# A change to a kernel

A Trainium2 kernel in Tile for eight cores. Each change is traced through the code before it is run; then its result is given, and at the end why.

## The inputs

From the reference program:

~~~python
D_MODEL = 1024
BATCH = 1
SEQ = 128
DEPTH = 1
DEC_BATCH = 1
DEC_SEQ = 512
PAST_LEN = 128
GRID_W = 64
N_HEADS = 6
HEAD_DIM = 64
V_DIM = 2 * HEAD_DIM
ATTN_QK_WIDTH = N_HEADS * 2 * HEAD_DIM
ATTN_V_WIDTH = N_HEADS * V_DIM
N_FOURIER_GROUPS = 4
FOURIER_GROUP_DIM = 64
FOURIER_WIDTH = N_FOURIER_GROUPS * FOURIER_GROUP_DIM
IN_WIDTH = 2 * ATTN_QK_WIDTH + ATTN_V_WIDTH + FOURIER_WIDTH + 2 * D_MODEL
N_EXPERTS = 16
CAPACITY_FACTOR = 2
D_FF = 2816
ROPE_THETA = 10000.0
Q_BLOCK = 128
EPS = 1e-6
SUBLN_EPS = 1e-5
N_MOD = 6
kernel_name = 'hybrid_diffusion_diffattn_fnet_ec'
_drawn_inputs = setup_float32
def setup_float32(seed: int = 0) -> dict:
    key = jax.random.key(0)
    ks = jax.random.split(key, 32)
    f32 = jnp.float32
    nrm = lambda k, shape, s: jax.random.normal(k, shape, f32) * s
    return {
        'x_prompt': nrm(ks[0], (BATCH, SEQ, D_MODEL), 1.0),
        'x_sample': nrm(ks[1], (DEC_BATCH, DEC_SEQ, D_MODEL), 1.0),
        'c': nrm(ks[2], (DEC_BATCH, D_MODEL), 1.0),
        'cache_k': nrm(ks[3], (DEC_BATCH, DEPTH, N_HEADS, PAST_LEN, 2 * HEAD_DIM), 1.0),
        'cache_v': nrm(ks[4], (DEC_BATCH, DEPTH, N_HEADS, PAST_LEN, V_DIM), 1.0),
        'c_ctx': nrm(ks[5], (D_MODEL,), 1.0),
        'w_mod': nrm(ks[6], (DEPTH, D_MODEL, N_MOD * D_MODEL), 0.5 * D_MODEL ** -0.5),
        'b_mod': nrm(ks[7], (DEPTH, N_MOD * D_MODEL), 0.02),
        'g_pre_mix': 1.0 + nrm(ks[8], (DEPTH, D_MODEL), 0.02),
        'g_post_mix': 1.0 + nrm(ks[9], (DEPTH, D_MODEL), 0.02),
        'g_pre_ffn': 1.0 + nrm(ks[10], (DEPTH, D_MODEL), 0.02),
        'g_post_ffn': 1.0 + nrm(ks[11], (DEPTH, D_MODEL), 0.02),
        'w_in': nrm(ks[12], (DEPTH, D_MODEL, IN_WIDTH), D_MODEL ** -0.5),
        'lam_q1': nrm(ks[13], (DEPTH, HEAD_DIM), 0.1),
        'lam_k1': nrm(ks[14], (DEPTH, HEAD_DIM), 0.1),
        'lam_q2': nrm(ks[15], (DEPTH, HEAD_DIM), 0.1),
        'lam_k2': nrm(ks[16], (DEPTH, HEAD_DIM), 0.1),
        'g_subln': 1.0 + nrm(ks[17], (DEPTH, V_DIM), 0.02),
        'w_proj_attn': nrm(ks[18], (DEPTH, ATTN_V_WIDTH, D_MODEL), ATTN_V_WIDTH ** -0.5),
        'w_proj_fourier': nrm(ks[19], (DEPTH, FOURIER_WIDTH, D_MODEL), FOURIER_WIDTH ** -0.5),
        'w_out': nrm(ks[20], (DEPTH, D_MODEL, D_MODEL), D_MODEL ** -0.5),
        'w_router': nrm(ks[21], (DEPTH, D_MODEL, N_EXPERTS), D_MODEL ** -0.5),
        'w_gate': nrm(ks[22], (DEPTH, N_EXPERTS, D_MODEL, D_FF), D_MODEL ** -0.5),
        'w_up': nrm(ks[23], (DEPTH, N_EXPERTS, D_MODEL, D_FF), D_MODEL ** -0.5),
        'w_down': nrm(ks[24], (DEPTH, N_EXPERTS, D_FF, D_MODEL), D_FF ** -0.5),
    }
def setup_float32(seed=0):
    import zlib
    import numpy as np
    out = dict(_drawn_inputs(seed))
    spreads = {}
    factors = {'g_post_ffn': 8.0, 'lam_k1': 2.902, 'lam_k2': 2.874, 'g_subln': 3.295}
    for name, (base, spread) in spreads.items():
        noise = np.random.default_rng([zlib.crc32(name.encode()), seed]).standard_normal(out[name].shape)
        drawn = base * np.exp(spread * noise) if base else spread * noise
        out[name] = __import__('jax').numpy.asarray(drawn.astype(out[name].dtype))
    for name, factor in factors.items():
        out[name] = (out[name] * factor).astype(out[name].dtype)
    return out
def setup_inputs():
    return {k: jnp.asarray(v).astype(jnp.bfloat16) for k, v in setup_float32(0).items()}
~~~

## The kernel

This version passes the check below. Parts that the changes do not touch are left out, as marked.

~~~python
import numpy as np
import concourse.bass as bass
from concourse import mybir
C8 = ("core_a", "core_b", "hbm")
F32 = mybir.dt.float32
BF = mybir.dt.bfloat16
ACT = mybir.ActivationFunctionType
ALU = mybir.AluOpType
AX = mybir.AxisListType
GROUPS = [list(range(8))]
NF = 2816
def input_shard_spec():
    e = (None, C8, None, None)
    return {"w_gate": e, "w_up": e, "w_down": e, "w_mod": (None, None, C8), "b_mod": (None, C8)}
def _tables():
    import ml_dtypes
    bf = ml_dtypes.bfloat16
    p = np.arange(128)
    ident = np.eye(128)
    swap = np.zeros((128, 128))
    for dst in range(128):
        i = dst % 32
        if i < 16:
# ... lines 24 to 36 stand in the diff
    d64 = np.concatenate([np.kron(np.eye(2), np.cos(a64)) * sc, np.kron(np.eye(2), -np.sin(a64)) * sc], 1)
    tt = (4 * np.arange(128)[None, :] + np.arange(4)[:, None]).reshape(-1)
    ang = 2 * np.pi * ((p[:, None] * tt[None, :]) % 512) / 512
    f = np.concatenate([np.cos(ang), np.sin(ang), -np.cos(ang), d64], 1)
# ... lines 41 to 57 stand in the diff
        return T.matmul(out, lhsT, rhs, start=start, stop=stop, skip_group_check=True)
    def hl(hi, lo, src, eng=None):
        S.copy(hi, src)
        V.tensor_tensor(lo, src, hi, ALU.subtract)
    wg, wu, wd = ins["w_gate"], ins["w_up"], ins["w_down"]
    last_w = []
    def wdma(out, in_):
        i = SY.dma_start(out=out, in_=in_)
# ... lines 66 to 69 left out
        last_w.append(i)
        return i
    import contextlib
    st = contextlib.ExitStack()
    with st:
        keep = st.enter_context(tc.sbuf_pool(name="keep", bufs=1))
        psum_st = contextlib.ExitStack()
        psum = psum_st.enter_context(tc.psum_pool(name="psum", bufs=1))
        big = st.enter_context(tc.sbuf_pool(name="big", bufs=1))
        KB = 1024
        class Zone:
            def __init__(self, lo, hi):
                self.pos, self.hi = int((lo - 26) * KB), int((hi - 26) * KB)
            def tile(self, shape, dt, name, bufs=1):
                n = int(np.prod(shape[1:])) * (4 if dt == F32 else 2)
                n = (n + 31) // 32 * 32
                off = self.pos
                self.pos += n * bufs
                assert self.pos <= self.hi, (name, self.pos, self.hi)
                if bufs == 1:
                    return big.tile(shape, dt, name=name, offset=off)
                return lambda i: big.tile(shape, dt, name=f"{name}{i}", offset=off + (i % bufs) * n)
        nbank = [0]
        def bank(name, dt=F32, b=None):
            if b is None:
                b = nbank[0] % 8
                nbank[0] += 1
            return psum.tile([128, 512 if dt == F32 else 1024], dt, name=name, tag=f"ps{b}")
        NS = 39
        slots = []
        loaded = [0]
        units = {}
        order = []
        for e in range(2):
            for u in range(11):
                order += [(e, 0, u), (e, 1, u)]
            order += [(e, 2, u) for u in range(11)]
        def free_zone(lo, hi):
            a = lo
            while a + 4 <= hi + 1e-6:
                slots.append(int((a - 26) * KB))
                a += 4
        def load(n):
            for _ in range(n):
                i = loaded[0]
                if i >= len(order):
                    return
                e, wch, u = order[i]
                t = big.tile([128, 2048], BF, name=f"w{i}", offset=slots[i] if i < NS else slots[i - NS])
                if wch == 2:
                    v = t[:].rearrange("p (a d) -> p a d", a=2)
                    wdma(v, wd[0, e, u * 256:(u + 1) * 256, :].rearrange("(p a) d -> p a d", a=2))
                else:
                    v = t[:].rearrange("p (k f) -> p k f", k=8)
                    w = wg if wch == 0 else wu
                    wdma(v, w[0, e, :, u * 256:(u + 1) * 256].rearrange("(k p) f -> p k f", p=128))
# ... lines 126 to 137 stand in the diff
        mall = keep.tile([128, 48, 2], F32, name="mall")
        a1x = keep.tile([128, 8, 80], F32, name="a1x")
        a2x = keep.tile([128, 8, 80], F32, name="a2x")
        g2x = keep.tile([128, 8, 80], F32, name="g2x")
        s2x = keep.tile([128, 8, 80], F32, name="s2x")
# ... lines 143 to 149 stand in the diff
        hpool = Zone(49, 89)
        xpool = Zone(99, 131)
        att = Zone(99, 131)
        four = Zone(131, 171)
        wpo = Zone(171, 203)
        gpay = mix.tile([128, 8, 2, 80], F32, name="gpay")
        grec = mix.tile([128, 8, 2, 80], F32, name="grec")
        opay = mix.tile([128, 8, 2, 80], BF, name="opay")
        orec = mix.tile([128, 8, 2, 80], BF, name="orec")
        kvp = mix.tile([128, 2, 128], BF, name="kvp")
        kvr = mix.tile([128, 8, 2, 128], BF, name="kvr")
        man_st = contextlib.ExitStack()
        man_st.enter_context(tc.manual_schedule(engines={mybir.EngineType.PE, mybir.EngineType.DVE, mybir.EngineType.Activation, mybir.EngineType.SP}))
        vrc = keep.tile([22, 128], BF, name="vrc")
        SY.dma_start(out=vrc[0:8, :], in_=ins["c"][0].rearrange("(k p) -> k p", p=128))
        SY.dma_start(out=vrc[16:22, :], in_=ins["b_mod"][0].rearrange("(k p) -> k p", p=128))
        S.dma_start(out=vrc[8:16, :], in_=ins["c_ctx"].rearrange("(k p) -> k p", p=128))
        wm = xpool.tile([128, 8, 768], BF, name="wm")
        wmsrc = ins["w_mod"][0].rearrange("(k p) f -> p k f", p=128)
        SY.dma_start(out=wm[:, 0:4], in_=wmsrc[:, 0:4])
        S.dma_start(out=wm[:, 4:8], in_=wmsrc[:, 4:8])
        xt = xpool.tile([128, 5, 1024], BF, name="xt")
        xsrc = ins["x_sample"][0].rearrange("(i p) d -> p i d", p=128)
        SY.dma_start(out=xt[:, 0:2], in_=xsrc[:, 0:2])
        SY.dma_start(out=xt[:, 2:4], in_=xsrc[:, 2:4])
        SY.dma_start(out=xt[:, 4], in_=ins["x_prompt"][0])
        G.memset(idb[:], 0.0)
        G.affine_select(idb[:], idb[:], [[-1, 128]], ALU.not_equal, 1.0, base=0, channel_multiplier=1)
# ... lines 178 to 181 left out
        G.dma_start(out=vrow[38:39, :], in_=ins["g_subln"][0:1, :])
# ... lines 183 to 185 left out
        win = hpool.tile([128, 5, 8, 128], BF, name="win")
# ... lines 187 to 209 left out
        mready = V.scalar_tensor_tensor(mloc[:], mloc[:], 0.5, cnd[:, 16:22].unsqueeze(2).broadcast_to([128, 6, 2]), ALU.mult, ALU.add)
        with tc.collective(replica_groups=GROUPS, shared_outs=[mall[:]], sems=1) as cc:
            cc.remote_dma_broadcast_einops(
                mall[:].rearrange("p (r c) s -> p r (c s)", r=8), mloc[:].rearrange("p c s -> p (c s)"), remote_sem=cc.sems[0], repeat="R p f -> S p R f"
            )
            cc.wait_inc(cc.sems[0], 16, acquire=[mall[:]])
# ... lines 216 to 219 left out
        after(win_load(1, 768), mready)
        win_load(2, 1536)
        ck = mix.tile([128, 128], BF, name="ck")
# ... lines 223 to 230 stand in the diff
        vhi = att.tile([128, 6, 128], BF, name="vhi")
        vlo = att.tile([128, 6, 128], BF, name="vlo")
        cb = four.tile([128, 2, 1792], BF, name="cb")
        SY.dma_start(out=cb[:], in_=d_cb[:, :].rearrange("p (a f) -> p a f", a=2))
        lamr = mix.tile([128, 4, 64], BF, name="lamr")
        for j, nm in enumerate(["lam_q1", "lam_k1", "lam_q2", "lam_k2"]):
            G.dma_start(out=lamr[:, j, :], in_=ins[nm][0:1, :].broadcast_to([128, 64]))
        wpa = wpo.tile([128, 6, 1024], BF, name="wpa")
        wpf = wpo.tile([128, 2, 1024], BF, name="wpf")
        wo = wpo.tile([128, 8, 1024], BF, name="wo")
        SY.dma_start(out=wpa[:], in_=ins["w_proj_attn"][0].rearrange("(k p) f -> p k f", p=128))
        SY.dma_start(out=wpf[:], in_=ins["w_proj_fourier"][0].rearrange("(k p) f -> p k f", p=128))
        SY.dma_start(out=wo[:], in_=ins["w_out"][0].rearrange("(k p) f -> p k f", p=128))
        xo = mix.tile([80, 1024], BF, name="xo")
# ... lines 245 to 250 stand in the diff
            return mall[:, 8 * i:8 * i + 8, :]
        def gv(j):
            return vT[:, 8 * j:8 * j + 8]
# ... lines 254 to 256 left out
        for i in range(5):
            pb = bank("pxt", BF, 4 + i % 4)
            for k in range(8):
                T.transpose(pb[:, k * 128:(k + 1) * 128], xt[:, i, k * 128:(k + 1) * 128], idb[:])
            V.tensor_copy(xT[:, :, i * 128:(i + 1) * 128], pb[:].rearrange("p (a b) -> p a b", a=8))
            S.activation(junk[:], xt[:, i], ACT.Square, accum_out=ss[:, i:i + 1])
        pv2 = bank("pv2", BF, 1)
# ... lines 264 to 284 left out
        khi = att.tile([128, 768], BF, name="khi")
# ... lines 286 to 337 left out
        SY.dma_start(out=vhi[:, 0, :], in_=ins["cache_v"][0, 0, bass.ds(head, 1)].rearrange("o t d -> (o t) d"))
# ... lines 339 to 342 left out
        def gate_mm(j, b0, b1, k0, k1):
            gb[j] = b0, b1
            for k in range(k0, k1):
                for hx in (hhi, hlo):
                    f = k == 0 and hx is hhi
                    l = k == 7 and hx is hlo
                    mm(b0, win[:, 3 + j, k], hx[:, k, 0:512], f, l)
                    mm(b1[:, 0:128], win[:, 3 + j, k], hx[:, k, 512:640], f, l)
                    if hx is hhi:
                        mm(b1[:, 128:132], win[:, 3 + j, k], shm[:, k].rearrange("p s h -> p (s h)"), False, k == 7)
        def gate_fin(j):
            ge = gef_
            b0, b1 = gb[j]
            V.reduce_sum(zb[:, 3 + j], b1[:, 128:132].rearrange("p (s h) -> p s h", s=2), axis=AX.X)
            V.tensor_scalar(zb[:, 3 + j], zb[:, 3 + j], 0.5, None, ALU.mult)
            V.tensor_tensor(ge[:, 0:512], b0, rstb[:, 0:512], ALU.mult)
            V.tensor_tensor(ge[:, 512:640], b1[:, 0:128], rstb[:, 512:640], ALU.mult)
            S.activation(gpay[:, :, j, 0:64], ge[:, 0:512].rearrange("p (s t) -> p s t", s=8), ACT.Tanh, scale=0.5, bias=zb[:, 3 + j, 0:1])
            S.activation(gpay[:, :, j, 64:80], ge[:, 512:640].rearrange("p (s t) -> p s t", s=8), ACT.Tanh, scale=0.5, bias=zb[:, 3 + j, 1:2])
        V.reduce_sum(zb[:, 0:3], bsh[:, 0:12].rearrange("p (j s h) -> p j s h", j=3, s=2), axis=AX.X)
        for j, src in enumerate((bq, bk)):
# ... lines 364 to 393 left out
        pfn = att.tile([128, 2, 640], F32, name="p", bufs=2)
        mxf = att.tile([128, 12], F32, name="mx", bufs=5)
        ahf = att.tile([128, 640], BF, name="ah", bufs=2)
        alf = att.tile([128, 640], BF, name="al", bufs=2)
        sqf = att.tile([128, 128], F32, name="sq", bufs=2)
        on = att.tile([128, 5, 128], F32, name="on")
        gate_fin(0)
        psum_st.close()
        att_st = contextlib.ExitStack()
        apsum = att_st.enter_context(tc.psum_pool(name="apsum", bufs=1))
        pts, mxs, sbk, ptb, ahs = {}, {}, {}, {}, {}
        def nkeys(qi):
            return 128 if qi == 4 else 640
        def s_mm(qi):
            qs = slice(qi * 128, qi * 128 + 128)
            sbk[qi] = bs = [apsum.tile([128, 1024], F32, name="bs", tag=f"s{c}") for c in range(2)]
            mxs[qi] = mxf(qi)
            for c in range(2):
                rr = slice(64 * c, 64 * c + 64)
                b, kk = (bs[c][:, 384:512], slice(640, 768)) if qi == 4 else (bs[c][:, 512:1024], slice(128, 640))
                mm(b, qhi[rr, qs], khi[rr, kk], True, False)
                if qi < 4:
                    o = bs[c][:, 384:512]
                    mm(o, qhi[rr, qs], khi[rr, 0:128], True, False)
                    mm(o, qlo[rr, qs], khi[rr, 0:128], False, True)
                mm(b, qlo[rr, qs], khi[rr, kk], False, False)
                mm(b, qhi[rr, qs], klo[rr, kk], False, True)
        def s_max(qi):
            mx, bs, nk = mxs[qi], sbk[qi], nkeys(qi)
# ... lines 423 to 432 stand in the diff
            V.reciprocal(mx[:, 10:12], mx[:, 8:10])
            V.scalar_tensor_tensor(mx[:, 9:10], mx[:, 11:12], lam[:, 2:3], mx[:, 8:9], ALU.mult, ALU.mult)
            V.scalar_tensor_tensor(p[:, 0, 0:nk], p[:, 1, 0:nk], mx[:, 9:10], p[:, 0, 0:nk], ALU.mult, ALU.add)
        def a_tr(qi):
            p, nt = pts[qi], nkeys(qi) // 128
# ... lines 438 to 444 stand in the diff
        def a_lo(qi):
            ah, al = ahs[qi]
            nk = nkeys(qi)
            V.tensor_tensor(al[:, 0:nk], ptb[qi][:, 0:nk], ah[:, 0:nk], ALU.subtract)
        pos = {}
        def a_av(qi):
            ah, al = ahs[qi]
            po = pos[qi] = apsum.tile([128, 512], F32, name="po", tag="po")
            seq = []
            for t in range(nkeys(qi) // 128):
                vt = 5 if qi == 4 else t
                a = slice(t * 128, (t + 1) * 128)
                seq.append((ah[:, a], vhi[:, vt]))
                if vt > 0:
                    seq.append((ah[:, a], vlo[:, vt]))
                seq.append((al[:, a], vhi[:, vt]))
# ... lines 461 to 467 stand in the diff
        def a_fin(qi):
            mx = mxs[qi]
            V.tensor_scalar(on[:, qi], pos[qi][:, 0:128], mx[:, 10:11], mx[:, 1:2], ALU.mult, ALU.mult)
# ... lines 471 to 473 left out
        def dmm(out, terms):
            seq = []
            for idx, toff, r in terms:
                rh = cb[:, 0, 0:1536].rearrange("p (a t) -> p a t", a=3)[:, toff:toff + 2, r * 128:(r + 1) * 128]
                rl = cb[:, 1, 0:1536].rearrange("p (a t) -> p a t", a=3)[:, toff:toff + 2, r * 128:(r + 1) * 128]
                h_, l_ = (vhi[:, 5], vlo[:, 5]) if idx == 5 else (bh[:, idx], bl[:, idx])
# ... lines 480 to 495 left out
        def fft_b(r):
            terms = [[(0, 0, 0)], [(2, 0, 1), (4, 1, 1)], [(1, 0, 2)], [(2, 0, 3), (3, 1, 3)], [(5, 0, 0)]][r]
            o = apsum.tile([128, 512], F32, name="pf", tag="pf")[:, 0:256].rearrange("p (a u) -> p a u", a=2)
# ... lines 499 to 506 left out
            return lambda: V.scalar_tensor_tensor(dstl, o, w, dsth, ALU.mult, ALU.subtract)
        def fft_c(t0, n):
            o = apsum.tile([128, 512], F32, name="pf", tag="pf")[:, 0:n]
            sl = slice(t0, t0 + n)
            seq = []
            for a in range(2):
                cs = slice(1536 + a * 128, 1536 + a * 128 + 128)
                seq += [(cb[:, 0, cs], xh[:, a, sl]), (cb[:, 1, cs], xh[:, a, sl]), (cb[:, 0, cs], xl[:, a, sl])]
            for m, (l, r) in enumerate(seq):
# ... lines 516 to 530 stand in the diff
                f = pieces.pop(0)()
                if f is not None:
                    late.append(f)
        late = []
# ... lines 535 to 573 stand in the diff
            V.scalar_tensor_tensor(pay[:, sl], pt[:, 0:n * 128], gsub[:], fmm[:, sl], ALU.mult, ALU.add)
        for sl, d0, w in ((slice(0, 512), 0, 64), (slice(512, 640), 64, 16)):
# ... lines 576 to 606 stand in the diff
            T.transpose(pxo[:, k * 80:(k + 1) * 80], xo[:, k * 128:(k + 1) * 128], idb[0:80, 0:80])
        V.tensor_copy(xTo[:], pxo[:, 0:640].rearrange("p (k t) -> p k t", k=8))
        tb = keep.tile([128, 8, 2, 3], F32, name="tb")
        V.tensor_tensor(tb[:, :, :, 0], mod(2), gv(1).unsqueeze(2).broadcast_to([128, 8, 2]), ALU.mult)
        V.tensor_tensor(tb[:, :, :, 1], mod(5), gv(3).unsqueeze(2).broadcast_to([128, 8, 2]), ALU.mult)
        V.tensor_scalar(tb[:, :, :, 2], mod(4), 1.0, None, ALU.add)
# ... lines 613 to 632 stand in the diff
                dt_ = hf * 4 + d4
                ds_ = slice(dt_ * 128, dt_ * 128 + 128)
                o = slice(d4 * 80, d4 * 80 + 80)
                for e in range(6):
                    for a in range(2):
                        mm(pa[:, o], wpa[:, e, ds_], orec[:, e, a], e == 0 and a == 0, e == 5 and a == 1)
# ... lines 639 to 782 stand in the diff
        ye = [fp.tile([80, 1024], BF, name=f"ye{e}") for e in range(2)]
        hidf = fp.tile([128, 22, 80], BF, name="hid", bufs=2)
        sgf = fp.tile([128, 480], F32, name="sg", bufs=2)
        groups = [(0, 6), (6, 12), (12, 18), (18, 22)]
        nsg = 0
        for e in range(2):
            hid = hidf(e)
            for j0, j1 in groups:
                n = (j1 - j0) * 80
                bg, bu = bank("bg"), bank("bu")
# ... lines 793 to 824 left out
        with tc.collective(replica_groups=GROUPS, shared_outs=[cr[:]], sems=1) as cc:
            cc.remote_dma_broadcast_einops(cr[:], cp[:].rearrange("p s k t -> p s (k t)"), remote_sem=cc.sems[0], rearrange="R p S f -> S p R f")
            cc.wait_inc(cc.sems[0], 16, acquire=[cr[:]])
        y2 = fp.tile([128, 8, 80], F32, name="y2")
        y2q = fp.tile([128, 8, 80], F32, name="y2q")
        for hf in range(2):
# ... lines 831 to 833 left out
            h4 = slice(hf * 4, hf * 4 + 4)
# ... lines 835 to 846 left out
        for hf in range(2):
            ph = bank("phf")
# ... lines 849 to 852 left out
        with tc.collective(replica_groups=GROUPS, shared_outs=[fin[:]], sems=1) as cc:
            cc.remote_dma_broadcast_einops(fin[:], fr[:], remote_sem=cc.sems[0], repeat="R p f -> S p R f")
            cc.wait_inc(cc.sems[0], 16, acquire=[fin[:]])
        SY.dma_start(out=outs[1][0].rearrange("(r p) d -> p r d", r=8), in_=fin[0:64])
        S.dma_start(out=outs[0][0].rearrange("(r p) d -> p r d", r=8), in_=fin[64:80])
~~~

## The check

Each version is built for the chip and then run in the instruction-level simulator with its race detector on. The run must end, and the outputs must be finite and agree with the reference within bounds. A version can fail by a data race, a semaphore race, a deadlock, NaN or inf, wrong values, a read of memory that it has not written, or a refusal by the build. The simulator fills memory that was never written with NaN and refuses most reads of bytes that still belong to an earlier tile. Tile gives a tile its slot at its first write; tiles of one tag take their slots in the order in which the code first writes them, while other ready work may be reordered; a deadlock over slots is found when the kernel is built.

## Change 1, to the kernel above

~~~diff
--- before.py
+++ after.py
@@ -24,13 +24,11 @@
             swap[dst + 16, dst] = -1.0
         else:
             swap[dst - 16, dst] = 1.0
-    i2 = np.zeros((128, 64))
-    i2[p, p % 64] = 1.0
     fr = 10000.0 ** (-(p % 16) / 16.0)
     isrow = (p % 64) < 32
     t = np.arange(512)
     ar = fr[:, None] * np.where(isrow[:, None], (t // 64)[None, :], (t % 64)[None, :])
-    consta = np.concatenate([ident, swap, i2, np.cos(ar), np.sin(ar)], 1).astype(np.float32)
+    consta = np.concatenate([swap, np.cos(ar), np.sin(ar)], 1).astype(np.float32)
     q = np.arange(64)
     a64 = 2 * np.pi * ((q[:, None] * q[None, :]) % 64) / 64
     sc = 1.0 / np.sqrt(512 * 64)
@@ -41,17 +39,23 @@
     fh = f.astype(np.float32).astype(bf)
     fl = (f - fh.astype(np.float64)).astype(bf)
     constb = np.concatenate([fh, fl], 1)
+    rr = p // 16
+    wl = rr[None, :] > rr[:, None]
+    wm_ = p[None, :] >= p[:, None]
+    wn = rr[None, :] >= rr[:, None]
+    win = (np.concatenate([wl, wl, wl, wm_, wn, wn, wn], 1) * 1e-37).astype(bf)
     msk = np.zeros((8, 128, 2), np.float32)
     msk[:6, :, 0] = 1.0
     msk[6:, :, 1] = 1.0
-    return consta, constb, msk
+    return consta, constb, msk, win
 def kernel(tc, ins, outs):
     nc = tc.nc
     V, S, G, T, SY = nc.vector, nc.scalar, nc.gpsimd, nc.tensor, nc.sync
-    consta, constb, msk = _tables()
+    consta, constb, msk, winc = _tables()
     d_ca = nc.inline_tensor(consta, name="consta")
     d_cb = nc.inline_tensor(constb, name="constb")
     d_msk = nc.inline_tensor(msk, name="mskt")
+    d_win = nc.inline_tensor(winc, name="winc")
     pid = SY.partition_id()
     head = pid % 6
     def mm(out, lhsT, rhs, start, stop):
@@ -126,12 +130,10 @@
                 units[e, wch, u] = v
                 loaded[0] += 1
         ident = keep.tile([128, 128], F32, name="identf")
-        i2 = keep.tile([128, 64], F32, name="i2")
         idb = keep.tile([128, 128], BF, name="idb")
         ones = keep.tile([128, 128], F32, name="ones")
-        bd = keep.tile([128, 128], F32, name="bd")
-        win_t = keep.tile([128, 960], BF, name="wint")
-        winp = keep.tile([128, 128], BF, name="winp")
+        wint = keep.tile([128, 896], BF, name="wint")
+        dum = keep.tile([128, 1], F32, name="dum")
         iota = keep.tile([128, 64], F32, name="iota")
         msks = keep.tile([128, 2], F32, name="msks")
         vT = keep.tile([128, 64], F32, name="vT")
@@ -143,7 +145,6 @@
         xTo = keep.tile([128, 8, 80], F32, name="xTo")
         epsb = keep.tile([128, 1], F32, name="epsb")
         wr = keep.tile([128, 8, 16], BF, name="wr")
-        wrf = keep.tile([128, 8, 16], F32, name="wrf")
         lam = keep.tile([128, 4], F32, name="lam")
         nhalf = keep.tile([128, 5], F32, name="nhalf")
         mix = Zone(26, 49)
@@ -223,8 +224,8 @@
         SY.dma_start(out=ck[:], in_=ins["cache_k"][0, 0, bass.ds(head, 1)].rearrange("o t d -> (o t) d"))
         ca = four.tile([128, consta.shape[1]], F32, name="ca")
         SY.dma_start(out=ca[:], in_=d_ca[:, :])
-        swap = ca[:, 128:256]
-        rCf, rSf = ca[:, 320:832], ca[:, 832:1344]
+        swap = ca[:, 0:128]
+        rCf, rSf = ca[:, 128:640], ca[:, 640:1152]
         win_load(3, 2560)
         win_load(4, 3584)
         SY.dma_start(out=msks[:], in_=d_msk[bass.ds(pid, 1)].rearrange("o p t -> (o p) t"))
@@ -245,6 +246,7 @@
         SY.dma_start(out=xo[0:64], in_=ins["x_sample"][0, bass.ds(pid * 64, 64)])
         SY.dma_start(out=xo[64:80], in_=ins["x_prompt"][0, bass.ds(pid * 16, 16)])
         SY.dma_start(out=wr[:], in_=ins["w_router"][0].rearrange("(k p) e -> p k e", p=128))
+        SY.dma_start(out=wint[:], in_=d_win[:, :])
         free_zone(89, 99)
         load(2)
         def mod(i):
@@ -423,10 +425,12 @@
             for c in range(2):
                 V.reduce_max(mx[:, c:c + 1], bs[c][:, 384:384 + nk], axis=AX.X)
                 V.tensor_scalar(mx[:, 4 + c:5 + c], mx[:, c:c + 1], -0.125, None, ALU.mult)
-        def s_exp(qi):
+        def s_exp(qi, c):
             mx, bs, nk = mxs[qi], sbk[qi], nkeys(qi)
-            p = pts[qi] = pfn(qi)
-            for c in range(2):
+            if c == 0:
+                pts[qi] = pfn(pos_[qi])
+            p = pts[qi]
+            if True:
                 S.activation(p[:, c, 0:nk], bs[c][:, 384:384 + nk], ACT.Exp, scale=0.125, bias=mx[:, 4 + c:5 + c], accum_out=mx[:, 8 + c:9 + c])
         def s_mix(qi):
             mx, p, nk = mxs[qi], pts[qi], nkeys(qi)
@@ -438,7 +442,7 @@
             pt = ptb[qi] = apsum.tile([128, 1024], F32, name="pt", tag="pt")
             for t in range(nt):
                 T.transpose(pt[:, t * 128:(t + 1) * 128], p[:, 0, t * 128:(t + 1) * 128], ident[:])
-            ahs[qi] = ahf(qi), alf(qi)
+            ahs[qi] = ahf(pos_[qi]), alf(pos_[qi])
         def a_hi(qi):
             nk = nkeys(qi)
             S.copy(ahs[qi][0][:, 0:nk], ptb[qi][:, 0:nk])
@@ -461,7 +465,7 @@
             for n, (l, r) in enumerate(seq):
                 mm(po[:, 0:128], l, r, n == 0, n == len(seq) - 1)
             mx = mxs[qi]
-            sq = sqf(qi)
+            sq = sqf(pos_[qi])
             S.activation(sq[:], po[:, 0:128], ACT.Square, scale=mx[:, 10:11], accum_out=mx[:, 0:1])
             G.tensor_scalar(mx[:, 1:2], mx[:, 0:1], 1.0 / 128, 1e-5, ALU.mult, ALU.add)
             G.tensor_tensor(mx[:, 1:2], mx[:, 1:2], nhalf[:, 0:1], ALU.pow)
@@ -516,15 +520,14 @@
                 mm(o, l, r, m == 0, m == 5)
             S.activation(fmm[:, sl], o, ACT.Copy, scale=msks[:, 1:2])
         fft_a()
+        seq_ = [0, 4, 1, 2, 3]
+        pos_ = {q: n for n, q in enumerate(seq_)}
         s_mm(0)
         s_max(0)
-        s_exp(0)
-        gt = apsum.tile([128, 1024], F32, name="gt", tag="pt")
-        gate_mm(1, gt[:, 0:512], gt[:, 512:1024], 0, 5)
-        s_mm(1)
-        gate_mm(1, gt[:, 0:512], gt[:, 512:1024], 5, 8)
+        s_exp(0, 0)
+        s_exp(0, 1)
+        s_mm(4)
         s_mix(0)
-        gate_fin(1)
         pieces = [lambda r=r: fft_b(r) for r in range(5)] + [lambda a=a: fft_c(*a) for a in ((0, 256), (256, 256), (512, 128))]
         def piece():
             if pieces:
@@ -535,39 +538,43 @@
         def flush():
             while late:
                 late.pop(0)()
-        for i in range(5):
-            if i < 4:
-                s_max(i + 1)
-                s_exp(i + 1)
+        for n, i in enumerate(seq_):
+            nx = seq_[n + 1] if n < 4 else None
+            if nx is not None:
+                s_max(nx)
+                s_exp(nx, 0)
             flush()
             a_tr(i)
-            if 0 < i < 4:
+            a_hi(i)
+            if nx is not None:
+                s_exp(nx, 1)
+            a_lo(i)
+            if n < 4:
                 piece()
-            if i < 3:
-                s_mm(i + 2)
-            a_hi(i)
-            a_lo(i)
-            if i > 0:
-                a_fin(i - 1)
+            if n < 3:
+                s_mm(seq_[n + 2])
+            if n == 4:
+                gate_mm(1, gt[:, 0:512], gt[:, 512:1024], 3, 5)
+            a_av(i)
+            if n > 0:
+                a_fin(seq_[n - 1])
             flush()
-            if i < 4:
-                s_mix(i + 1)
-            a_av(i)
-            piece()
+            if nx is not None:
+                s_mix(nx)
+            if n < 4:
+                piece()
+            if n == 3:
+                gt = apsum.tile([128, 1024], F32, name="gt", tag="s0")
+                gate_mm(1, gt[:, 0:512], gt[:, 512:1024], 0, 3)
+        gate_mm(1, gt[:, 0:512], gt[:, 512:1024], 5, 8)
         flush()
-        a_fin(4)
-        att_st.close()
-        psum = st.enter_context(tc.psum_pool(name="psum2", bufs=1))
-        pk = bank("pk", BF, 1)
-        T.transpose(pk[:, 0:128], khi[:, 640:768], idb[:])
-        S.copy(kvp[:, 0], pk[:, 0:128])
-        G.tensor_copy(kvp[:, 1], vhi[:, 5])
+        a_fin(seq_[4])
         free_zone(49, 89)
         gsub = keep.tile([128, 1], F32, name="gsub")
         V.tensor_scalar(gsub[:], vT[:, 38:39], 1.0 - (0.8 - 0.6 * float(np.exp(0.0))), msks[:, 0:1], ALU.mult, ALU.mult)
         pay = four.tile([128, 640], F32, name="pay")
         for i0, n in ((0, 4), (4, 1)):
-            pt = bank("pot", F32, 6 + i0 // 4)
+            pt = apsum.tile([128, 1024], F32, name="pot", tag="pt") if n == 4 else apsum.tile([128, 512], F32, name="pot", tag="pf")
             for i in range(n):
                 T.transpose(pt[:, i * 128:(i + 1) * 128], on[:, i0 + i], ident[:])
             sl = slice(i0 * 128, (i0 + n) * 128)
@@ -576,31 +583,25 @@
             hi = opay[:, :, 0, d0:d0 + w]
             lo = opay[:, :, 1, d0:d0 + w]
             hl(hi, lo, pay[:, sl].rearrange("p (s t) -> p s t", s=8))
-        with tc.collective(replica_groups=GROUPS, shared_outs=[grec[:], orec[:], kvr[:]], sems=3) as cc:
+        gate_fin(1)
+        S.activation(dum[:], ones[:, 0:1], ACT.Sqrt)
+        att_st.close()
+        psum = st.enter_context(tc.psum_pool(name="psum2", bufs=1))
+        pk = psum.tile([128, 1024], BF, name="pk", tag="ps1")
+        T.transpose(pk[:, 0:128], khi[:, 640:768], idb[:])
+        S.copy(kvp[:, 0], pk[:, 0:128])
+        G.tensor_copy(kvp[:, 1], vhi[:, 5])
+        with tc.collective(replica_groups=GROUPS, shared_outs=[grec[:], orec[:]], sems=2) as cc:
             cc.remote_dma_broadcast_einops(
                 grec[:].rearrange("p s a t -> p s (a t)"), gpay[:].rearrange("p s a t -> p s (a t)"), remote_sem=cc.sems[0], rearrange="R p S f -> S p R f"
             )
             cc.wait_inc(cc.sems[0], 16, acquire=[grec[:]])
             cc.remote_dma_broadcast_einops(
-                kvr[:].rearrange("p s a t -> p s (a t)"), kvp[:].rearrange("p a t -> p (a t)"), remote_sem=cc.sems[1], repeat="R p f -> S p R f"
+                orec[:].rearrange("p s a t -> p s (a t)"), opay[:].rearrange("p s a t -> p s (a t)"), remote_sem=cc.sems[1], rearrange="R p S f -> S p R f"
             )
-            cc.wait_inc(cc.sems[1], 16, acquire=[kvr[:]])
-            cc.remote_dma_broadcast_einops(
-                orec[:].rearrange("p s a t -> p s (a t)"), opay[:].rearrange("p s a t -> p s (a t)"), remote_sem=cc.sems[2], rearrange="R p S f -> S p R f"
-            )
-            cc.wait_inc(cc.sems[2], 16, acquire=[orec[:]])
-        G.memset(bd[:], 0.0)
-        G.memset(bd[0:64, 0:64], 1.0)
-        G.memset(bd[64:128, 64:128], 1.0)
+            cc.wait_inc(cc.sems[1], 16, acquire=[orec[:]])
         G.memset(epsb[:], 1e-6)
-        G.memset(win_t[:], 1e-37)
-        for hh in range(2):
-            G.affine_select(win_t[64 * hh:64 * hh + 64, :], win_t[64 * hh:64 * hh + 64, :], [[1, 960]], ALU.is_ge, 0.0, base=-448, channel_multiplier=-1)
-        G.memset(winp[:], 1e-37)
-        G.affine_select(winp[:], winp[:], [[1, 128]], ALU.is_ge, 0.0, base=0, channel_multiplier=-1)
         G.iota(iota[:], [[1, 64]], base=0, channel_multiplier=0, allow_small_or_imprecise_dtypes=True)
-        G.tensor_copy(wrf[:], wr[:])
-        G.tensor_copy(i2[:], ca[:, 256:320])
         man_st.close()
         pxo = bank("pxo", BF)
         for k in range(8):
@@ -613,20 +614,17 @@
         V.tensor_tensor(tb[:, :, :, 2], tb[:, :, :, 2], gv(2).unsqueeze(2).broadcast_to([128, 8, 2]), ALU.mult)
         for s, sl in ((0, slice(0, 64)), (1, slice(64, 80))):
             w = sl.stop - sl.start
-            for dst, src in ((a1x, tb[:, :, s, 0]), (a2x, tb[:, :, s, 1]), (g2x, tb[:, :, s, 2]), (s2x, mod(3)[:, :, s])):
+            for dst, src in ((a1x, tb[:, :, s, 0]), (g2x, tb[:, :, s, 2]), (s2x, mod(3)[:, :, s]), (a2x, tb[:, :, s, 1])):
                 G.tensor_copy(dst[:, :, sl], src.unsqueeze(2).broadcast_to([128, 8, w]))
-        for h in range(6):
-            SY.dma_start(out=outs[2][0, 0, h], in_=kvr[:, h, 0])
-            SY.dma_start(out=outs[3][0, 0, h], in_=kvr[:, h, 1])
         free_zone(131, 171)
         free_zone(115, 131)
         load(24)
         tok = Zone(99, 115)
         tok2 = Zone(171, 204)
         mgh = tok.tile([128, 8, 80], BF, name="mgh")
-        taf = tok.tile([128, 4, 80], F32, name="ta", bufs=1)
-        tff = tok.tile([128, 4, 80], F32, name="tf", bufs=1)
         mgl = tok.tile([128, 8, 80], BF, name="mgl")
+        ta = tok.tile([128, 4, 80], F32, name="ta")
+        tf = tok.tile([128, 4, 80], F32, name="tf")
         for hf in range(2):
             pa, pf = bank("pa"), bank("pfb")
             for d4 in range(4):
@@ -639,144 +637,137 @@
                 for e in range(2):
                     for a in range(2):
                         mm(pf[:, o], wpf[:, e, ds_], orec[:, 6 + e, a], e == 0 and a == 0, e == 1 and a == 1)
-            ta, tf = taf, tff
             h4 = slice(hf * 4, hf * 4 + 4)
             V.scalar_tensor_tensor(ta[:], grec[:, h4, 0], 1.0, pa[:, 0:320].rearrange("p (k t) -> p k t", k=4), ALU.add, ALU.mult)
             V.scalar_tensor_tensor(tf[:], grec[:, h4, 1], 1.0, pf[:, 0:320].rearrange("p (k t) -> p k t", k=4), ALU.add, ALU.mult)
             V.tensor_tensor(ta[:], ta[:], tf[:], ALU.add)
             S.activation(mgh[:, h4], ta[:], ACT.Copy, scale=0.5)
             V.scalar_tensor_tensor(mgl[:, h4], ta[:], 0.5, mgh[:, h4], ALU.mult, ALU.subtract)
-        yT = tok.tile([128, 8, 80], F32, name="yT")
+        ya = tok.tile([128, 8, 80], F32, name="ya")
         ysq = tok.tile([128, 8, 80], F32, name="ysq")
-        for hf in range(2):
-            py = bank("py")
-            for e4 in range(4):
-                es = slice((hf * 4 + e4) * 128, (hf * 4 + e4 + 1) * 128)
-                o = slice(e4 * 80, e4 * 80 + 80)
-                for k in range(8):
-                    mm(py[:, o], wo[:, k, es], mgh[:, k], k == 0, False)
-                    mm(py[:, o], wo[:, k, es], mgl[:, k], False, k == 7)
-            h4 = slice(hf * 4, hf * 4 + 4)
-            v = py[:, 0:320].rearrange("p (k t) -> p k t", k=4)
-            S.activation(ysq[:, h4], v, ACT.Square)
-            V.tensor_copy(yT[:, h4], v)
-        def norm_rstd(sqt, name):
+        pys = [bank("py"), bank("py")]
+        for k in range(8):
+            for e in range(8):
+                o = pys[e // 4][:, (e % 4) * 80:(e % 4) * 80 + 80]
+                mm(o, wo[:, k, e * 128:(e + 1) * 128], mgh[:, k], k == 0 and e % 4 == 0, False)
+                mm(o, wo[:, k, e * 128:(e + 1) * 128], mgl[:, k], False, k == 7)
+        def tt2(out, in0, in1, op):
+            V.tensor_tensor(out[:, 0:5], in0[:, 0:5], in1[:, 0:5], op)
+            G.tensor_tensor(out[:, 5:8], in0[:, 5:8], in1[:, 5:8], op)
+        def norm_rstd(name):
             b = bank("pn")
             for k in range(8):
-                mm(b[:, 0:80], ones[:], sqt[:, k], k == 0, k == 7)
+                mm(b[:, 0:80], ones[:], ysq[:, k], k == 0, k == 7)
             r = tok.tile([128, 80], F32, name=name)
             S.activation(r[:], b[:, 0:80], ACT.Sqrt, scale=1.0 / 1024, bias=epsb[:])
             V.reciprocal(r[:], r[:])
             return r[:].unsqueeze(1).broadcast_to([128, 8, 80])
+        for hf in range(2):
+            h4 = slice(hf * 4, hf * 4 + 4)
+            v = pys[hf][:, 0:320].rearrange("p (k t) -> p k t", k=4)
+            S.activation(ysq[:, h4], v, ACT.Square)
+            V.tensor_tensor(ya[:, h4], v, a1x[:, h4], ALU.mult)
+        r1 = norm_rstd("r1")
         x1 = keep.tile([128, 8, 80], F32, name="x1")
-        r1 = norm_rstd(ysq, "r1")
-        V.tensor_tensor(yT[:], yT[:], r1, ALU.mult)
-        V.tensor_tensor(yT[:], yT[:], a1x[:], ALU.mult)
-        V.tensor_tensor(x1[:], xTo[:], yT[:], ALU.add)
-        S.activation(ysq[:], x1[:], ACT.Square)
-        r2 = norm_rstd(ysq, "r2")
-        h2 = tok.tile([128, 8, 80], F32, name="h2")
-        V.tensor_tensor(h2[:], x1[:], r2, ALU.mult)
-        V.tensor_tensor(h2[:], h2[:], g2x[:], ALU.mult)
-        V.tensor_tensor(h2[:], h2[:], s2x[:], ALU.add)
+        tt2(ya, ya, r1, ALU.mult)
+        tt2(x1, xTo, ya, ALU.add)
+        S.activation(ysq[:, 0:5], x1[:, 0:5], ACT.Square)
+        S.activation(ysq[:, 5:8], x1[:, 5:8], ACT.Square)
+        tt2(ya, x1, g2x, ALU.mult)
+        r2 = norm_rstd("r2")
+        S.activation(dum[:], epsb[:], ACT.Exp)
+        h2b = tok.tile([128, 8, 80], BF, name="h2b")
+        h2l = tok.tile([128, 8, 80], BF, name="h2l")
+        tt2(ya, ya, r2, ALU.mult)
+        tt2(ya, ya, s2x, ALU.add)
+        for ks in (slice(0, 5), slice(5, 8)):
+            S.copy(h2b[:, ks], ya[:, ks])
+        tt2(h2l, ya, h2b, ALU.subtract)
         free_zone(26, 46)
         load(5)
-        h2d = tok2.tile([128, 8, 128], F32, name="h2d")
-        G.tensor_copy(h2d[:, :, 0:64], h2[:, :, 0:64])
-        G.tensor_copy(h2d[:, :, 64:128], h2[:, :, 0:64])
+        h2r = tok2.tile([80, 1024], BF, name="h2r")
+        ph = bank("ph", BF)
+        for k in range(8):
+            T.transpose(ph[0:80, k * 128:(k + 1) * 128], h2b[:, k], idb[:])
         pl = bank("pl")
-        for k in range(8):
-            mm(pl[:, 0:16], h2d[:, k], wrf[:, k], k == 0, k == 7)
-        pl2 = bank("pl2")
-        for k in range(8):
-            mm(pl2[0:16, 0:16], h2[:, k, 64:80], wrf[:, k], k == 0, k == 7)
-        apay = keep.tile([128, 8], F32, name="apay")
-        appay = keep.tile([16, 8, 2], F32, name="appay")
-        for src, np_ in ((pl, 128), (pl2, 16)):
-            sm = keep.tile([128, 2], F32, name=f"sm{np_}")
-            ex = keep.tile([128, 16], F32, name=f"ex{np_}")
-            V.reduce_max(sm[0:np_, 0:1], src[0:np_, 0:16], axis=AX.X, negate=True)
-            S.activation(ex[0:np_], src[0:np_, 0:16], ACT.Exp, bias=sm[0:np_, 0:1], accum_out=sm[0:np_, 1:2])
-            V.reciprocal(sm[0:np_, 1:2], sm[0:np_, 1:2])
-            if np_ == 128:
-                ev = ex[:].rearrange("p (s e) -> p s e", e=2)
-                V.tensor_scalar(apay[0:64], ev[0:64, :, 0], sm[0:64, 1:2], None, ALU.mult)
-                V.tensor_scalar(apay[64:128], ev[64:128, :, 1], sm[64:128, 1:2], None, ALU.mult)
-            else:
-                V.tensor_scalar(appay[:].rearrange("p s e -> p (s e)"), ex[0:16], sm[0:16, 1:2], None, ALU.mult)
-        h2r = tok2.tile([80, 1024], BF, name="h2r")
-        for hf in range(2):
-            ph = bank("ph")
-            for k4 in range(4):
-                T.transpose(ph[0:80, k4 * 128:(k4 + 1) * 128], h2[:, hf * 4 + k4], ident[:])
-            S.copy(h2r[:, hf * 512:(hf + 1) * 512], ph[0:80, :])
-        a1 = keep.tile([128, 8], F32, name="a1")
-        apr = keep.tile([128, 2], F32, name="apr")
-        h2s = tok2.tile([64, 8, 1024], BF, name="h2s")
-        h2p = tok2.tile([128, 1024], BF, name="h2p")
-        with tc.collective(replica_groups=GROUPS, shared_outs=[a1[:], apr[:], h2s[:], h2p[:]], sems=4) as cc:
-            cc.remote_dma_broadcast_einops(a1[:].unsqueeze(2), apay[:].unsqueeze(2), remote_sem=cc.sems[0], rearrange="R p S f -> S p R f")
+        for a, hx in enumerate((h2b, h2l)):
+            for k in range(8):
+                mm(pl[0:80, 0:16], hx[:, k], wr[:, k], a == 0 and k == 0, a == 1 and k == 7)
+        sm = keep.tile([80, 2], F32, name="sm")
+        ex = keep.tile([80, 16], F32, name="ex")
+        apay = keep.tile([80, 16], F32, name="apay")
+        V.reduce_max(sm[:, 0:1], pl[0:80, 0:16], axis=AX.X, negate=True)
+        S.activation(ex[:], pl[0:80, 0:16], ACT.Exp, bias=sm[:, 0:1], accum_out=sm[:, 1:2])
+        V.reciprocal(sm[:, 1:2], sm[:, 1:2])
+        V.tensor_scalar(apay[:], ex[:], sm[:, 1:2], None, ALU.mult)
+        S.copy(h2r[:, 0:512], ph[0:80, 0:512])
+        V.tensor_copy(h2r[:, 512:1024], ph[0:80, 512:1024])
+        S.activation(dum[:], epsb[:], ACT.Silu)
+        a1 = keep.tile([128, 5, 2], F32, name="a1")
+        h2g = tok2.tile([128, 5, 1024], BF, name="h2g")
+        with tc.collective(replica_groups=GROUPS, shared_outs=[a1[:], h2g[:], kvr[:]], sems=3) as cc:
+            cc.remote_dma_broadcast_einops(
+                a1[:], apay[:].rearrange("p (s e) -> p s e", e=2), remote_sem=cc.sems[0], rearrange="R (g p) S e -> S (R p) g e", sizes={"p": 16}
+            )
             cc.wait_inc(cc.sems[0], 16, acquire=[a1[:]])
-            cc.remote_dma_broadcast_einops(apr[:], appay[:], remote_sem=cc.sems[1], rearrange="R p S e -> S (R p) e")
-            cc.wait_inc(cc.sems[1], 16, acquire=[apr[:]])
-            cc.remote_dma_broadcast_einops(h2s[:], h2r[0:64, :], remote_sem=cc.sems[2], repeat="R p f -> S p R f")
-            cc.wait_inc(cc.sems[2], 16, acquire=[h2s[:]])
-            cc.remote_dma_broadcast_einops(h2p[:], h2r[64:80, :], remote_sem=cc.sems[3], repeat="R p f -> S (R p) f")
-            cc.wait_inc(cc.sems[3], 16, acquire=[h2p[:]])
+            cc.remote_dma_broadcast_einops(h2g[:], h2r[:], remote_sem=cc.sems[1], repeat="R (g p) f -> S (R p) g f", sizes={"p": 16})
+            cc.wait_inc(cc.sems[1], 16, acquire=[h2g[:]])
+            cc.remote_dma_broadcast_einops(
+                kvr[:].rearrange("p s a t -> p s (a t)"), kvp[:].rearrange("p a t -> p (a t)"), remote_sem=cc.sems[2], repeat="R p f -> S p R f"
+            )
+            cc.wait_inc(cc.sems[2], 16, acquire=[kvr[:]])
         xe = keep.tile([128, 8, 2, 80], BF, name="xe")
         pg = [keep.tile([80, 8, 80], BF, name=f"pg{e}") for e in range(2)]
-        rd = tok.tile([128, 8, 64], F32, name="rd")
-        V.tensor_tensor(rd[:], i2[:].unsqueeze(1).broadcast_to([128, 8, 64]), a1[:].unsqueeze(2).broadcast_to([128, 8, 64]), ALU.mult)
-        prow = bank("prow")
-        mm(prow[:], bd[:], rd[:].rearrange("p a b -> p (a b)"), True, True)
-        rank = keep.tile([128, 8], F32, name="rank")
+        rank = keep.tile([128, 5, 2], F32, name="rank")
         jk = tok2.tile([128, 512], BF, name="jk")
-        for r in range(8):
-            V.scalar_tensor_tensor(jk[:], prow[:], a1[:, r:r + 1], win_t[:, 448 - 64 * r:960 - 64 * r], ALU.subtract, ALU.is_ge, accum_out=rank[:, r:r + 1])
-        rdp = tok2.tile([128, 2, 128], F32, name="rdp")
-        V.tensor_tensor(rdp[:], ident[:].unsqueeze(1).broadcast_to([128, 2, 128]), apr[:].unsqueeze(2).broadcast_to([128, 2, 128]), ALU.mult)
-        prp = bank("prp")
-        mm(prp[:, 0:256], ones[:], rdp[:].rearrange("p a b -> p (a b)"), True, True)
-        rankp = keep.tile([128, 2], F32, name="rankp")
+        rd = tok2.tile([128, 2, 5, 128], F32, name="rd")
+        prows = []
         for e in range(2):
-            V.scalar_tensor_tensor(jk[:, 0:128], prp[:, e * 128:(e + 1) * 128], apr[:, e:e + 1], winp[:], ALU.subtract, ALU.is_ge, accum_out=rankp[:, e:e + 1])
-        oh = tok2.tile([64, 8, 2, 64], BF, name="oh")
+            idv = ident[:].unsqueeze(1).broadcast_to([128, 5, 128])
+            V.tensor_tensor(rd[:, e], idv, a1[:, :, e].unsqueeze(2).broadcast_to([128, 5, 128]), ALU.mult)
+            pr = bank("prow"), bank("prp")
+            mm(pr[0][:], ones[:], rd[:, e, 0:4].rearrange("p a b -> p (a b)"), True, True)
+            mm(pr[1][:, 0:128], ones[:], rd[:, e, 4], True, True)
+            prows.append(pr)
+        oh = tok2.tile([128, 4, 2, 64], BF, name="oh")
         ohp = tok2.tile([128, 2, 16], BF, name="ohp")
         for e in range(2):
-            ps = slice(64 * e, 64 * e + 64)
-            V.tensor_tensor(oh[:, :, e], iota[ps].unsqueeze(1).broadcast_to([64, 8, 64]), rank[ps].unsqueeze(2).broadcast_to([64, 8, 64]), ALU.is_equal)
-        V.tensor_tensor(ohp[:], iota[:, 0:16].unsqueeze(1).broadcast_to([128, 2, 16]), rankp[:].unsqueeze(2).broadcast_to([128, 2, 16]), ALU.is_equal)
+            for g in range(4):
+                V.scalar_tensor_tensor(jk[:], prows[e][0][:], a1[:, g, e:e + 1], wint[:, (3 - g) * 128:(3 - g) * 128 + 512], ALU.subtract, ALU.is_ge, accum_out=rank[:, g, e:e + 1])
+            V.scalar_tensor_tensor(jk[:, 0:128], prows[e][1][:, 0:128], a1[:, 4, e:e + 1], wint[:, 384:512], ALU.subtract, ALU.is_ge, accum_out=rank[:, 4, e:e + 1])
+            V.tensor_tensor(oh[:, :, e], iota[:].unsqueeze(1).broadcast_to([128, 4, 64]), rank[:, 0:4, e].unsqueeze(2).broadcast_to([128, 4, 64]), ALU.is_equal)
+        V.tensor_tensor(ohp[:], iota[:, 0:16].unsqueeze(1).broadcast_to([128, 2, 16]), rank[:, 4].unsqueeze(2).broadcast_to([128, 2, 16]), ALU.is_equal)
         for hf in range(2):
             pxe = bank("pxe")
             for k4 in range(4):
                 ks = slice((hf * 4 + k4) * 128, (hf * 4 + k4 + 1) * 128)
-                for r in range(8):
-                    mm(pxe[:, k4 * 128:(k4 + 1) * 128], h2s[:, r, ks], oh[:, r].rearrange("p e s -> p (e s)"), r == 0, r == 7)
+                for g in range(4):
+                    mm(pxe[:, k4 * 128:(k4 + 1) * 128], h2g[:, g, ks], oh[:, g].rearrange("p e s -> p (e s)"), g == 0, g == 3)
             pv4 = pxe[:].rearrange("p (k e s) -> p k e s", k=4, e=2)
             for e in range(2):
                 (S.copy if e else V.tensor_copy)(xe[:, hf * 4:hf * 4 + 4, e, 0:64], pv4[:, :, e])
         pxp = bank("pxp")
         for k in range(8):
-            mm(pxp[:, k * 32:k * 32 + 32], h2p[:, k * 128:(k + 1) * 128], ohp[:].rearrange("p e s -> p (e s)"), True, True)
+            mm(pxp[:, k * 32:k * 32 + 32], h2g[:, 4, k * 128:(k + 1) * 128], ohp[:].rearrange("p e s -> p (e s)"), True, True)
         for e in range(2):
-            V.tensor_copy(xe[:, :, e, 64:80], pxp[:, 0:256].rearrange("p (k e s) -> p k e s", k=8, e=2)[:, :, e])
-        a1b = tok2.tile([64, 2, 8], F32, name="a1b")
-        V.tensor_copy(a1b[:, 0], a1[0:64])
-        V.tensor_copy(a1b[:, 1], a1[64:128])
-        ohg = tok2.tile([64, 8, 2, 64], BF, name="ohg")
+            (S.copy if e else V.tensor_copy)(xe[:, :, e, 64:80], pxp[:, 0:256].rearrange("p (k e s) -> p k e s", k=8, e=2)[:, :, e])
+        ohg = tok2.tile([128, 4, 2, 64], BF, name="ohg")
         for e in range(2):
-            G.tensor_tensor(ohg[:, :, e], oh[:, :, e], a1b[:, e].unsqueeze(2).broadcast_to([64, 8, 64]), ALU.mult)
+            G.tensor_tensor(ohg[:, :, e], oh[:, :, e], a1[:, 0:4, e].unsqueeze(2).broadcast_to([128, 4, 64]), ALU.mult)
         ohgp = tok2.tile([128, 2, 16], BF, name="ohgp")
-        G.tensor_tensor(ohgp[:], ohp[:], apr[:].unsqueeze(2).broadcast_to([128, 2, 16]), ALU.mult)
+        G.tensor_tensor(ohgp[:], ohp[:], a1[:, 4].unsqueeze(2).broadcast_to([128, 2, 16]), ALU.mult)
         for e in range(2):
             G.memset(pg[e][:], 0.0)
             pt = bank("ptg", BF)
-            for r in range(8):
-                T.transpose(pt[0:64, r * 64:(r + 1) * 64], ohg[:, r, e], idb[0:64, 0:64])
-            V.tensor_copy(pg[e][0:64, :, 0:64], pt[0:64, 0:512].rearrange("p (r t) -> p r t", r=8))
+            for g in range(4):
+                T.transpose(pt[0:64, g * 128:(g + 1) * 128], ohg[:, g, e], idb[:])
+            V.tensor_copy(pg[e][0:64, :, 0:64].rearrange("s r (g p) -> s g r p", g=4), pt[0:64, 0:512].rearrange("s (g r p) -> s g r p", g=4, r=8))
             pt2 = bank("ptg2", BF)
             T.transpose(pt2[64:80, 0:128], ohgp[:, e], idb[:])
             V.tensor_copy(pg[e][64:80, :, 64:80], pt2[64:80, 0:128].rearrange("p (r t) -> p r t", r=8))
+        for h in range(6):
+            SY.dma_start(out=outs[2][0, 0, h], in_=kvr[:, h, 0])
+            SY.dma_start(out=outs[3][0, 0, h], in_=kvr[:, h, 1])
         free_zone(171, 203)
         load(8)
         fp = Zone(99, 115)
~~~

### Trace

1. Hunks in order.
- `_tables`: `consta` becomes swap, cos, sin (1152 columns). A new table `win` has seven 128-column blocks.
- keep tiles: `i2`, `bd`, `win_t`, `winp` and `wrf` go; `wint` [128,896] BF and `dum` come.
- `ca` slices move. One SY DMA fills `wint`.
- Attention: `s_exp` is split by `c`; the order is `seq_ = [0,4,1,2,3]`; `p`, `ah`, `al`, `sq` are indexed by `pos_`; `a_av` now precedes the previous `a_fin`; `gt` moves to tag "s0".
- `pot` moves into `apsum`; `gate_fin(1)` and the `pk`/`kvp` writes come later.
- First collective: `kvr` removed, sems 3 to 2. `bd`, window, `wrf` and `i2` setup removed.
- `outs[2]`/`outs[3]` DMAs move to after the one-hot transposes.
- Token part: `pys` banks, `tt2` split over V and G, hi/lo router, gather layout [128,5,...], new ranks. Second collective: `a1`, `h2g`, `kvr`, 3 sems.

2. Tables. `swap = ca[:, 0:128]`, `rCf` is 128:640 and `rSf` 640:1152; 128+512+512 = 1152, which agrees. The ties: row (g, r) against column (g', r') uses block 3-g+g'. For g'=g that is block 3, `wm_`, which is 1e-37 for the same or a later token, so a token does not count itself. For g'<g it is `wl`, 1e-37 only where r'>r; for g'>g it is `wn`, where r'>=r. Token order is R*64+g*16+p, so this is exact. g=3 starts at 0 and g=0 ends at 384+512 = 896. `wint` is filled by `SY.dma_start(out=wint[:], in_=d_win[:, :])` before use.

3. Do the attention PSUM tags fit? s0, s1 and pt take two banks each, po and pf one each, eight in all. Is `gt` on "s0" safe? The last `s_mm` is s_mm(3), issued at n=2. At n=3 `s_exp(3, 0)` reads bs[0], and `gt` is written at the end of that trip. The k ranges are 0..3, 3..5, 5..8, all of k. The start flag is only at k=0, and nothing else lies in those two banks.

4. Does `a_av(i)` before `a_fin(seq_[n - 1])` lock tag "po"? At n=1 the matmuls of tile 4 wait for the release of po(0), whose last reader is a_fin(0) on DVE. Ahead of it on DVE stand s_max(1), whose s_mm(1) was issued on PE in trip 0, and a_lo(4), which needs a_tr(4), earlier on PE. None needs a_av(4). G computes `mx[:, 1:2]` from the earlier Square. No cycle. At n=4 the chain is the same with a_fin(2).

5. Tag "pf": at n=0 fft_b(0) is followed by a flush, then fft_b(1) after s_mix, then the flush opening n=1. Eight pieces fill 2×4 trips. `p`, `ah` and `sq` with two buffers and positions 0..4 repeat at distance two; position n+2 is written after the readers of trip n in program order.

6. `pys`: start is set only at k=0, e%4=0 for hi. The PSUM page of the Trainium skill says `first_mm` clears the whole bank's bits, so e%4=1..3 overwrite at k=0 and add afterwards. `tt2` gives G only SBUF operands, which is legal. `epsb` and `ones` are written before `dum` uses them.

7. Router and gather: "R (g p) S e -> S (R p) g e" with p=16 turns 80 rows into 5 groups and 8 cores into 128 partitions. `pg` is filled by a transpose whose columns are R*16+p, viewed as (g r p) and written to (g p) per r; this agrees. Zone `tok`: six 1280-byte tiles, two of 2560, two of 320, 13440 of 16384. `tok2`: 2048+10240+1024+5120+1024+64+1024+64 = 20608 of 33792.

8. The moved `kvr`: who owns its bytes now? Mix starts at 26 KiB, and its first tiles are gpay 0..5120, grec 5120..10240, opay 10240..12800, orec 12800..15360, kvp 15360..15872, kvr 15872..19968. `free_zone(26, 46)` gives slots at 0, 4096, 8192, 12288, 16384, the last ending at 20480. The last two cover kvp and kvr. Before the change both were finished with ahead of this call; the send and the two output DMAs stood earlier. Now `load(5)` stands before the collective that reads `kvp` and writes `kvr`.

9. Which weights land there? The visible zones are 2 slots (89), 10 (49), 10 (131), 4 (115), then these 5, then 8: 39 = NS, so no other zone is missing. load(2) takes w0..w1, load(24) w2..w25, load(5) w26..w30. w29 is at 12288..16384, over the last 512 bytes of opay, orec, kvp and the first 512 bytes of kvr. w30 is at 16384..20480, over the rest of kvr (and ck and part of lamr, which die early). Both are down-projection units of expert 0, u=7 and u=8.

10. Does that only delay the weights? kvp is already written, so w29 must wait until its last reader, the third send of the second collective, is done. But `kvr` is first written by that collective, which is traced after w30's DMA. A slot is given at the first write, so in code order w30 takes 16384..20480 while kvr has none. kvr must then wait for w30 to be released. w30 is released after expert 0's down matmuls. Those need `hid`, which needs `xe`, which needs `h2g` and `a1` from the same collective. They also need w29, which waits for kvp, which waits for the send into kvr. Even if the three sends were scheduled separately, w29 → kvp release → kvr send → kvr slot → w30 release → down matmuls → w29 is a cycle.

11. What could open the cycle? If the scheduler gave kvr its place before w30, for example because w30 is held behind the blocked w29, the weights would only be late and the outputs right. The lines of `wdma` that may order the weights are left out, so this stays open. Should the kernel run at all, the DMAs `out=outs[2][0, 0, h], in_=kvr[:, h, 0]` come after `cc.wait_inc(cc.sems[2], ...)`, so no race appears there.

12. Forecast: the rank tables, PSUM tags, zone sums and the reordered attention loop close. The fault met first is the moved `kvr` exchange, behind `free_zone(26, 46)` and `load(5)` that take its bytes and those of `kvp`. A cycle over slots is expected when the kernel is built. The remaining chance is an allocation order that lets kvr go first.

Verdict before the run: it deadlocks (chance of passing: 34 in 100).

### Result

The version deadlocked.

~~~text
concourse.bass_interp.DeadlockException: Deadlock detected!
Tile w29_1414 (needed by I-1415, InstDMACopy from kernel.py::69) is waiting for a slot of tag 'offset=12288 bytes=4096 bufs=1 align_bytes=32' of pool 'big' (bufs=1); live tiles on the bytes of that tag's free slots: kvp_127.
If tiles on the same bytes must be live at the same time, give one of them other bytes, for example with offset= or a larger ring window.
Core 0, ins I-1457, InstRemoteDMABroadcastHostgenTriggerAnt from kernel.py::708 deadlocked waiting for instruction I-1415, InstDMACopy from kernel.py::69 to start in instruction I-1457
Core 0, ins I-1459, InstRemoteDMABroadcastHostgenTriggerAnt from kernel.py::709 deadlocked waiting for instruction I-1457, InstRemoteDMABroadcastHostgenTriggerAnt from kernel.py::708 to complete in instruction I-1459
Core 0, ins I-1460, InstRemoteWaitInc from kernel.py::712 deadlocked waiting for instruction I-1459, InstRemoteDMABroadcastHostgenTriggerAnt from kernel.py::709 to complete in instruction I-1460
Core 0, ins I-1460, InstRemoteWaitInc from kernel.py::712 deadlocked waiting for instruction I-1457, InstRemoteDMABroadcastHostgenTriggerAnt from kernel.py::708 to start in instruction I-1460
Core 0, ins I-1461, InstRemoteDMABroadcastHostgenTriggerAnt from kernel.py::713 deadlocked waiting for instruction I-1457, InstRemoteDMABroadcastHostgenTriggerAnt from kernel.py::708 to complete in instruction I-1461
Core 0, ins I-1461, InstRemoteDMABroadcastHostgenTriggerAnt from kernel.py::713 deadlocked waiting for instruction I-1460, InstRemoteWaitInc from kernel.py::712 to start in instruction I-1461
Core 0, ins I-1462, InstRemoteWaitInc from kernel.py::714 deadlocked waiting for instruction I-1461, InstRemoteDMABroadcastHostgenTriggerAnt from kernel.py::713 to complete in instruction I-1462
[cut]
~~~

## Trying a fix

Step 10 found the cycle. w29_1414 at offset=12288 waits for kvp_127; kvp is freed by the third send, behind line 708, the second collective's entry. Its shared output kvr overlaps w29 and w30, so I-1457 waits for I-1415. Both tiles need bytes outside free_zone(26, 46).

~~~diff
--- before.py
+++ after.py
@@ -158,6 +158,6 @@
         opay = mix.tile([128, 8, 2, 80], BF, name="opay")
         orec = mix.tile([128, 8, 2, 80], BF, name="orec")
-        kvp = mix.tile([128, 2, 128], BF, name="kvp")
-        kvr = mix.tile([128, 8, 2, 128], BF, name="kvr")
+        kvp = keep.tile([128, 2, 128], BF, name="kvp")
+        mix.pos += 4608
         man_st = contextlib.ExitStack()
         man_st.enter_context(tc.manual_schedule(engines={mybir.EngineType.PE, mybir.EngineType.DVE, mybir.EngineType.Activation, mybir.EngineType.SP}))
@@ -706,4 +706,5 @@
         a1 = keep.tile([128, 5, 2], F32, name="a1")
         h2g = tok2.tile([128, 5, 1024], BF, name="h2g")
+        kvr = tok2.tile([128, 8, 2, 128], BF, name="kvr")
         with tc.collective(replica_groups=GROUPS, shared_outs=[a1[:], h2g[:], kvr[:]], sems=3) as cc:
             cc.remote_dma_broadcast_einops(
~~~

w29 and w30 no longer touch kvp or kvr. kvr lies over wpf, whose readers come earlier, and its output DMAs precede free_zone(171, 203) and load(8). tok2 reaches 24704 of 33792 bytes; keep takes 512, less than the change freed. The gap of 4608 leaves other mix offsets unchanged. What stays open is a second fault in the rewritten loop or router that the deadlock hid. Chance of passing: 80 in 100.

The patched version passed the check.

The pass confirms that the overlap was the fault. The patch cures it for the check and keeps the later exchange; it was not run on a chip. "Both tiles need bytes outside" asks for more than the rule does: of the two, `kvr` is the one whose place closes the cycle, because the collective that first writes it waits for w29 and w30. With `kvr` elsewhere, w29 would by the rule merely wait for the send that reads `kvp`, but no run moved `kvr` alone. The price is 4608 idle bytes in `mix`, 512 in `keep`, and w34 waiting for `kvr`'s output DMAs. Sending before `load(5)` would be another way, which no run tried.

## Why change 1 failed

The deciding rule is settled for tiles placed by offset: overlapping tiles keep the first writes in program order, and each waits for the last use of the tiles written earlier on its bytes. A weight loaded ahead of an exchange therefore must not share bytes with both its source, already written and still unsent, and a destination that the exchange first writes, nor with such a destination alone where the weight's last use needs the result of that exchange. Before the change, the send and the `outs[2]` and `outs[3]` DMAs stood ahead of `free_zone(26, 46)`, so the weights merely waited for them.

On a chip. The build stops while the instructions are being ordered, so no program exists and nothing reaches a chip.

The trace in hindsight. Steps 8 to 10 decided it: the slot arithmetic, w29 over `kvp`, and the collective traced after the load.

Step 10 took a longer route, through w30's release and the down matmuls; the message shows a shorter one, in which the collective waits for w29's DMA merely to start. The w30 leg is not in the printed part of the message and rests on left-out lines of the expert loop.

Step 11's doubt, that the weights might only be late, is settled: the build stops. Its remark that the output DMAs do not race agrees with the patched version, where they still follow the third `cc.wait_inc` and the detector reported nothing.

Step 6 on `ones` rests on a write in left-out lines. The trace named no second fault, and none showed: the patched version keeps the new ranks, router and attention order and passes.

To carry over. When an exchange is moved later, list the byte ranges of its source and destination and check every `free_zone` and `load` that now stands before it; a tile loaded over a still-unsent source, ahead of the send in code order, waits for the send, and the build deadlocks if the exchange in turn waits for that tile, as it does when it first writes bytes that the tile also covers.
